# A change to a kernel

A Trainium2 kernel in raw Bass. Each change is traced through the code before it is run; then its result is given, and at the end why.

## The inputs

From the reference program:

~~~python
D_MODEL = 1024
BATCH = 1
SEQ = 512
DEPTH = 1
DEC_BATCH = 8
DEC_SEQ = 4
PAST_LEN = 2048
PAGE_SIZE = 128
D_MIX = D_MODEL
D_HGRN = D_MIX // 2
H_HGRN = 4
DK_HGRN = D_HGRN // H_HGRN
DV_HGRN = D_HGRN // H_HGRN
D_FOX = D_MIX - D_HGRN
H_FOX = 8
DH_FOX = D_FOX // H_FOX
D_FF = 2816
CHUNK_HGRN = 64
Q_BLOCK = 128
EPS = 1e-6
TINY = 1e-30
NEG = -1e30
D_IN = 4 * D_HGRN + 3 * D_FOX + H_FOX
kernel_name = 'hymba_hgrn2_fox_macaron_step'
_drawn_inputs = setup_inputs
def setup_inputs(seed: int = 0) -> dict:
    key = jax.random.key(seed)
    ks = jax.random.split(key, 24)
    n_pages = PAST_LEN // PAGE_SIZE
    n_used = DEC_BATCH * n_pages
    n_pool = n_used + max(1, n_used // 4)
    nrm = jax.random.normal
    f32 = jnp.float32
    page_table = jax.random.permutation(ks[0], n_pool)[:n_used].reshape(DEC_BATCH, n_pages).astype(jnp.int32)
    return {
        'x_prompt': nrm(ks[1], (BATCH, SEQ, D_MODEL), f32),
        'x_sample': nrm(ks[2], (DEC_BATCH, DEC_SEQ, D_MODEL), f32),
        'cache_k': nrm(ks[3], (DEPTH, n_pool, PAGE_SIZE, H_FOX, DH_FOX), f32),
        'cache_v': nrm(ks[4], (DEPTH, n_pool, PAGE_SIZE, H_FOX, DH_FOX), f32),
        'cache_logf': jax.nn.log_sigmoid(3.0 + nrm(ks[5], (DEPTH, n_pool, PAGE_SIZE, H_FOX), f32)),
        'state_hgrn': 0.5 * nrm(ks[6], (DEPTH, DEC_BATCH, H_HGRN, DK_HGRN, DV_HGRN), f32),
        'page_table': page_table,
        'norm_ffn1': 1.0 + 0.02 * nrm(ks[7], (DEPTH, D_MODEL), f32),
        'ffn1_w_in': nrm(ks[8], (DEPTH, D_MODEL, 2 * D_FF), f32) * D_MODEL ** -0.5,
        'ffn1_w_out': nrm(ks[9], (DEPTH, D_FF, D_MODEL), f32) * D_FF ** -0.5,
        'norm_mix': 1.0 + 0.02 * nrm(ks[10], (DEPTH, D_MODEL), f32),
        'w_in_mix': nrm(ks[11], (DEPTH, D_MODEL, D_IN), f32) * D_MODEL ** -0.5,
        'hgrn_lb': nrm(ks[12], (DEPTH, D_HGRN), f32),
        'fox_f_bias': 3.0 + 0.5 * nrm(ks[13], (DEPTH, H_FOX), f32),
        'hgrn_out_gain': 1.0 + 0.02 * nrm(ks[14], (DEPTH, D_HGRN), f32),
        'fox_out_gain': 1.0 + 0.02 * nrm(ks[15], (DEPTH, D_FOX), f32),
        'w_out_mix': nrm(ks[16], (DEPTH, D_MIX, D_MODEL), f32) * D_MIX ** -0.5,
        'norm_ffn2': 1.0 + 0.02 * nrm(ks[17], (DEPTH, D_MODEL), f32),
        'ffn2_w_in': nrm(ks[18], (DEPTH, D_MODEL, 2 * D_FF), f32) * D_MODEL ** -0.5,
        'ffn2_w_out': nrm(ks[19], (DEPTH, D_FF, D_MODEL), f32) * D_FF ** -0.5,
        'norm_final': 1.0 + 0.02 * nrm(ks[20], (D_MODEL,), f32),
    }
def setup_inputs(seed=0):
    import zlib
    import numpy as np
    out = dict(_drawn_inputs(seed))
    spreads = {}
    factors = {'norm_ffn1': 4.959,
     'hgrn_out_gain': 8.0,
     'fox_out_gain': 5.144,
     'norm_ffn2': 8.0,
     'norm_final': 2.963}
    for name, (base, spread) in spreads.items():
        noise = np.random.default_rng([zlib.crc32(name.encode()), seed]).standard_normal(out[name].shape)
        drawn = base * np.exp(spread * noise) if base else spread * noise
        out[name] = __import__('jax').numpy.asarray(drawn.astype(out[name].dtype))
    for name, factor in factors.items():
        out[name] = (out[name] * factor).astype(out[name].dtype)
    return out
~~~

## The kernel

This version passes the check below. Parts that the changes do not touch are left out, as marked.

~~~python
from contextlib import ExitStack
import numpy as np
import concourse.bass as bass
from concourse import mybir
F32 = mybir.dt.float32
F32R = mybir.dt.float32r
I32 = mybir.dt.int32
U8 = mybir.dt.uint8
ACT = mybir.ActivationFunctionType
ALU = mybir.AluOpType
AX_X = mybir.AxisListType.X
ds = bass.ds
P = 128
# ... lines 14 to 17 left out
SEQ = 512
DB, DS_ = 8, 4
NS = DB * DS_
T = SEQ + NS
HALF = T // 2
TT = SEQ // P
D_FF = 2816
KD = D // P
KF = D_FF // P
CHUNKS = (12, 10)
H_HG, H_FX, DH = 4, 8, 64
D_HG = D_FX = 512
D_IN = 4 * D_HG + 3 * D_FX + H_FX
MIX_TILES = (4 * D_HG + 3 * D_FX) // P
PAGES, PAGE, N_POOL = 16, 128, 160
PAST = PAGES * PAGE
UC = 2 * P
SLOT = max(CHUNKS) * UC
SCALE = DH ** -0.5
assert sum(CHUNKS) == KF and all(c % 2 == 0 for c in CHUNKS) and SEQ % P == 0
def build(nc, io):
    y_prompt, y_sample, k_prompt, v_prompt, lf_prompt, s_prompt, k_sample, v_sample, lf_sample, s_sample = io["outs"]
    ctx = ExitStack()
    with ctx:
        ROW = 4 * T
# ... lines 43 to 48 left out
        def at(name, shape, dt, offset):
            size = int(np.prod(shape[1:])) * (1 if dt == U8 else 4)
            assert offset + size <= END, (name, offset + size, END)
            return nc.alloc_sbuf_tensor_at(name, shape, dt, offset=offset)
        top = [C0]
        def const(name, shape, dt=F32):
            t = at(name, shape, dt, top[0])
            top[0] += (int(np.prod(shape[1:])) * (1 if dt == U8 else 4) + 31) // 32 * 32
            return t
# ... lines 58 to 66 left out
        pT = at("mix_projT", [P, MIX_TILES, T], F32, Z0 + 2 * KD * ROW)
# ... lines 68 to 83 left out
        RSTD_AT = top[0]
# ... lines 85 to 89 left out
        MS_AT = top[0]
# ... lines 91 to 93 left out
        root = sq
        y_warm = at("act_warm_out", [P, 1], F32, MS_AT)
        ident = const("ident", [P, P])
# ... lines 97 to 102 left out
        ps = ctx.enter_context(nc.psum_tensor("ps", [P, 8, 512], F32))
# ... lines 104 to 157 left out
        Y_ROWS = [slice(0, P)] * TT + [slice(P - NS, P)]
# ... lines 159 to 166 left out
        T_G, T_F, T_I, T_Q, T_FQ, T_FK, T_FV = (4 * n for n in range(7))
# ... lines 168 to 210 left out
        def mix_prologue(dve):
# ... lines 212 to 228 left out
            nc.vector.tensor_tensor(lb[:, :], hg_lb[:, :], hg_lb[:, :], ALU.subtract).then_inc(lb_step, 1)
# ... lines 230 to 234 left out
            nc.vector.tensor_tensor(lb[:, :], lb[:, :], lb[:, :], ALU.subtract).then_inc(lb_step, 1)
            dve.wait_ge(lb_step, 5)
            nc.vector.tensor_scalar(one_lb[:, :], lb[:, :], -1.0, 1.0, ALU.mult, ALU.add).then_inc(lb_step, 1)
        def make_mix_consts(pool):
# ... lines 239 to 270 left out
            nc.gpsimd.affine_select(two_heads[:, :].rearrange("p (a c) -> p a c", c=DH), two_heads[:, :].rearrange(
                "p (a c) -> p a c", c=DH), pattern=[[DH, 2], [0, DH]], compare_op=ALU.is_ge, fill=0.0, base=DH - 1,
# ... lines 273 to 278 left out
        class Steps:
            def __init__(self, name, steps):
                self.sem, self.steps = sem(name), steps.split()
            def after(self, step, turn=0):
                return turn * len(self.steps) + (self.steps.index(step) + 1)
        SETS, SET_PAGES = 4, 4
        HP = PAGE // 2
        K_RING, V_RING = 3, 6
        HEAD_AT = [2 + 9 * i for i in range(H_HG)]
        FOX_AT = 43
        UNIT_TILES = ((0, 1), (2,), (3,))
# ... lines 290 to 296 stand in the diff
        def unit_at(u):
            return FOX_AT + u + u // 6
        def value_turn(b, half, k):
            if b == DB - 1:
                return 8 * b + (9 if half == 0 else 11) + k // 2
            return 8 * b + (9 if half == 0 else 13) + k
# ... lines 303 to 321 left out
        M_AT = [RING + n * 4 * SLOT for n in range(6)]
        G_AT = [a + 4 * KD * UC for a in M_AT]
        class Area:
            def __init__(self, start, size):
                self.top, self.end = start, start + size
            def take(self, name, shape, dt=F32):
                t = at(name, shape, dt, self.top)
                self.top += (int(np.prod(shape[1:])) * 4 + 31) // 32 * 32
                assert self.top <= self.end, (name, self.top - self.end)
                return t
        def row(n):
            return Z0 + n * ROW
# ... lines 334 to 336 left out
        area = Area(M_AT[4], 4 * KD * UC)
        d_sfx = [area.take(f"d_suffix{n}", [P, 4 * PAGE]) for n in range(2)]
        d_p = area.take("d_prob", [P, 4 * PAGE])
        tmp = area.take("mix_tmp", [P, SEQ])
        area = Area(M_AT[5], 4 * KD * UC)
        d_pT = [area.take(f"d_probT{n}", [P, 2, 4, 2 * NR]) for n in range(2)]
        d_o = area.take("d_out", [P, D_FX])
        d_q = [area.take(f"d_queries{n}", [P, NJ * (NR + 2)]) for n in range(2)]
        d_pn = area.take("d_prob_new", [NR, NS])
        d_pTn = [area.take("d_probT_new0", [3 * NS, P], F32R), const("d_probT_new1", [3 * NS, P], F32R)]
        fx_z, fx_t, fx_lf = (at(f"forget_{n}", [H_FX, T], F32, a)
                             for n, a in (("z", RSTD_AT), ("t", MS_AT), ("log", SUMSQ_AT)))
        fx_cum = ffT
        lf_nat = const("lf_nat", [P, TT + 1, H_FX])
        area = Area(row(0), 8 * ROW)
        h_K = [area.take(f"h_k{n}", [P, SEQ]) for n in range(2)]
        h_Q = [area.take(f"h_q{n}", [P, SEQ]) for n in range(2)]
# ... lines 354 to 360 stand in the diff
        h_S = at("h_states", [P, TT, P], F32, MS_AT)
        area = Area(row(8), 4 * ROW)
        s_S0 = area.take("s_states", [P, H_HG, DB // 2, P])
        s_o = area.take("s_out", [P, P])
        area = Area(row(12), 4 * ROW)
        s_vw = [area.take(f"s_v_wide{n}", [3 * NS, DB // 2, P], F32R) for n in range(2)]
        s_v = area.take("s_v_nat", [3 * NS, H_HG * P], F32R)
        s_kn = area.take("s_k_nat", [3 * NS, H_HG * P], F32R)
        s_y = area.take("s_y", [P, P])
        LATER_AT = top[0]
        d_later = const("d_later_pages", [P, P])
        s_K = at("s_k", [P, H_HG * NS], F32, LATER_AT)
        s_Q = const("s_q", [P, H_HG * NS])
        s_T2, s_T4 = const("s_totals2", [P, H_HG * NS // 2]), const("s_totals4", [P, H_HG * NS // 4])
        s_sc = const("s_scores", [2 * NS, H_HG * NS])
        s_ss, s_ms, s_r, s_t = (const(f"s_norm_{n}", [P, 1]) for n in ("sum", "mean", "root", "step"))
# ... lines 377 to 384 stand in the diff
        prob = [area.take(f"prob{j}", [P, SEQ]) for j in range(2)]
        probT = [area.take(f"probT{j}", [P, SEQ]) for j in range(2)]
        fx_nmax, fx_sum = (area.take(f"fx_{n}", [P, 2, TT]) for n in ("neg_max", "sum"))
        fx_inv = area.take("fx_inv", [P, TT])
        fn_ss, fn_ms, fn_r, fn_t = (area.take(f"fx_norm_{n}", [P, TT, 2]) for n in ("sum", "mean", "root", "step"))
        oF = pT
        fs_q, fs_m, fs_r = (at(f"sample_norm_{n}", [P, NJ, NS], F32, row(2 * KD + T_I) + 4 * P * n) for n in range(3))
# ... lines 392 to 395 left out
        HIGHS, NEW = slice(0, 3 * NS), slice(2 * NR, 3 * NR)
# ... lines 397 to 417 left out
        h_pe = Steps("hg_pe", "vt kt state out yt")
        h_act = Steps("hg_act", "near0 near1 near2 near3 v kn sq0 sq1 sq2 sq3 ln root y0 y1 y2 y3")
        hS_step, hn_v, hfin = sem("hg_state_step"), sem("hg_norm_v"), sem("hg_final")
        S_stored, Sn_stored = sem("S_stored"), sem("Sn_stored")
# ... lines 422 to 430 left out
        aug_const = sem("aug_const")
        q_staged, k_staged = sem("q_staged"), sem("k_staged_s")
        head_rows = sem("head_rows")
        mask_wide = sem("mask_wide")
        fs_done, fs_max, fs_exp = (sem(n) for n in ("fs_done", "fs_max", "fs_exp"))
# ... lines 436 to 469 left out
        def later_pages_tensor(pe):
            pe.wait_ge(lf_scan, H_FX + 1)
            pe.wait_ge(mix_consts, 1)
            pe.matmul(LATER, d_later[:, :], d_tot[:, :], start=True, stop=True, skip_group_check=True).then_inc(tot_done, 1)
# ... lines 474 to 476 left out
        def suffix_vector(dve):
            dve.wait_ge(lf_scan, H_FX + 2)
            nc.vector.tensor_tensor(d_inc[:, :, :], d_tot[:, :].rearrange("p (h o) -> p h o", o=1)
                                    .to_broadcast([P, H_FX, PAGE]), d_inc[:, :, :], ALU.subtract).then_inc(suf_ready, 1)
# ... lines 481 to 578 left out
        def mix_stores_waited(sp):
# ... lines 580 to 583 left out
            sp.wait_ge(S_stored, 16 * H_HG)
# ... lines 585 to 603 left out
        def levels_tensor(pe, x):
            def blocks(lhs, rhs, level):
                reach = 2 ** max(level - NEAR, 0)
                for c in range(TT):
                    for g in range(4):
# ... lines 609 to 614 left out
                        mm = pe.matmul(ps[g * NS:(g + 1) * NS, B_L, out], lhs[:, k], rhs[:, q], start=True, stop=True,
                                       skip_group_check=True)
# ... lines 617 to 630 left out
        def heads_tensor(pe, x):
            for i in range(H_HG):
                n = x - HEAD_AT[i]
                if n == 6:
# ... lines 635 to 638 left out
                    mm.then_inc(h_pe.sem, 1)
                if n == 7:
# ... lines 641 to 644 left out
                    mm.then_inc(h_pe.sem, 1)
                if n == 8:
                    pe.wait_ge(h_act.sem, h_act.after("kn", i))
                    for c in range(TT):
                        mm = pe.matmul(ps[:, B_C, c * P:(c + 1) * P], h_kn[:, c, :], h_v[:, c, :], start=True, stop=True,
                                       skip_group_check=True)
                    mm.then_inc(h_pe.sem, 1)
                if n == 10:
# ... lines 653 to 655 left out
                    for c in range(TT):
                        o = ps[:, B_C, c * P:(c + 1) * P]
                        mm = pe.matmul(o, h_sc[i % 2][:, c * P:(c + 1) * P], h_v[:, c, :], start=True, stop=(c == 0),
                                       skip_group_check=True)
                        if c:
                            mm = pe.matmul(o, h_Q[i % 2][:, c * P:(c + 1) * P], h_S[:, c - 1, :], start=False, stop=True,
                                           skip_group_check=True)
                    mm.then_inc(h_pe.sem, 1)
                if n == 13:
# ... lines 665 to 667 left out
                    mm.then_inc(h_pe.sem, 1)
        def states_tensor(pe, x):
            def went(step):
                return s_pe.sem, 1
            def cross(hb, step, free):
                pe.wait_ge(s_dve.sem, s_dve.after(free))
                pe.wait_ge(S0_landed[hb], 16 * H_HG)
                for h in range(H_HG):
                    mm = pe.matmul(ps[h * NS:(h + 1) * NS, B_D, :], s_Q[:, h * NS:(h + 1) * NS],
                                   s_S0[:, h, :, :].rearrange("k b v -> k (b v)"), start=True, stop=True,
                                   skip_group_check=True)
                mm.then_inc(*went(step))
# ... lines 680 to 683 left out
            if x == 1:
                pe.wait_ge(s_act.sem, s_act.after("v"))
                pe.wait_ge(s_dve.sem, s_dve.after("q"))
                for h in range(H_HG):
                    s = slice(h * NS, (h + 1) * NS)
                    pe.matmul(ps[0:NS, B_D, h * NS:(h + 1) * NS], s_K[:, s], pT[:, T_Q + h, SEQ:T], start=True, stop=True,
                              skip_group_check=True)
                    mm = pe.matmul(ps[0:NS, B_D, P + h * NS:P + (h + 1) * NS], s_K[:, s], s_Q[:, s], start=True, stop=True,
                                   skip_group_check=True)
                mm.then_inc(*went("lv0"))
            if x == 3:
                pe.wait_ge(s_dve.sem, s_dve.after("t2"))
                for h in range(H_HG):
                    s = slice(h * NS, (h + 1) * NS)
                    mm = pe.matmul(ps[0:NS, B_D, h * NS:(h + 1) * NS], s_K[:, s], s_Q[:, s], start=True, stop=True,
                                   skip_group_check=True)
# ... lines 700 to 713 left out
            for hb in range(2):
                h = x - STATE_AT[hb]
                if 0 <= h < H_HG:
# ... lines 717 to 723 left out
                    pe.matmul(ps[:, B_D, :], s_kn[:, h * P:(h + 1) * P],
                              s_vw[h % 2][:, :, :].rearrange("t b v -> t (b v)"), start=True, stop=True,
                              skip_group_check=True).then_inc(*went(f"st{hb}{h}"))
            if x == 13:
                pe.wait_ge(s_dve.sem, s_dve.after("S03"))
                pe.wait_ge(s_act.sem, s_act.after("sc"))
                for h in range(H_HG):
                    mm = pe.matmul(ps[h * NS:(h + 1) * NS, B_D, 0:P], s_sc[:, h * NS:(h + 1) * NS],
                                   s_v[0:2 * NS, h * P:(h + 1) * P].bitcast(F32), start=True, stop=True,
                                   skip_group_check=True)
# ... lines 734 to 736 left out
            if x == 29:
                pe.wait_ge(s_act.sem, s_act.after("y"))
                pe.wait_ge(s_dve.sem, s_dve.after("S13"))
                pe.transpose(ps[:, B_D, 0:P], s_y[:, :], ident[:, :]).then_inc(*went("y"))
            c = x - KV_AT
            if 0 <= c < 2 * TT + 1:
                if c:
                    pe.wait_ge(kv_copied, c)
                else:
                    pe.wait_ge(s_dve.sem, s_dve.after("gain"))
                src, i = (T_FK, c) if c < TT + 1 else (T_FV, c - TT - 1)
                n = N_TOK[i]
# ... lines 749 to 754 stand in the diff
                    continue
# ... lines 756 to 772 stand in the diff
                h, r = divmod(u, 3)
                tiles = UNIT_TILES[r]
                if x == unit_at(u) + 3:
                    pe.wait_ge(fpt_copied, u + 1)
                    if r == 0:
                        if h:
# ... lines 779 to 782 left out
                    for t in tiles:
                        for s in range(t + 1):
                            for g in range(4):
                                rows = slice(g * NS, (g + 1) * NS)
                                mm = pe.matmul(ps[rows, B_C, t * DH:(t + 1) * DH],
                                               probT[u % 2][:, k * P + g * NS:k * P + (g + 1) * NS],
                                               v_nat[:, s, h * DH:(h + 1) * DH], start=(s == 0), stop=(s == t),
                                               skip_group_check=True)
# ... lines 791 to 840 left out
        def rows_tensor(pe, x):
            b, i = divmod(x, 8)
            if x == 3:
                pe.wait_ge(dc_step, 1)
                pe.wait_ge(fx_step, 6)
                pe.matmul(ps[:, B_M, M_CUM:M_CUM + NS], d_e8[:, :], fx_cum[:, SEQ:T], start=True, stop=True,
                          skip_group_check=True)
# ... lines 848 to 905 left out
        def products_tensor(pe, x):
            def scores(y, k):
# ... lines 908 to 910 left out
                for q in range(2):
                    g = 2 * half + q
                    c0 = (k * SET_PAGES + 2 * q) * HP
                    keys = d_kT[:, y % 2, :, c0:c0 + 2 * HP].rearrange("p r (m c) -> p m r c", c=HP)
                    mm = pe.matmul(ps[g * NR:(g + 1) * NR, B_S, pp * 2 * PAGE:(pp + 1) * 2 * PAGE],
                                   d_q[b % 2][:, j * NR:(j + 1) * NR], keys, start=(j == 0), stop=(j == NJ - 1),
                                   skip_group_check=True)
                mm.then_inc(qk_done, 1)
            def values(w, b, half, k):
# ... lines 920 to 925 left out
                for q in range(2):
                    g = 2 * (1 - half) + q
                    out = ps[g * NR:(g + 1) * NR, B_O, :]
                    pe.matmul(out, d_pT[b % 2][:, half, k, q * NR:(q + 1) * NR], src[:, q, :], start=(k == 0),
                              stop=(k == 3), skip_group_check=True).then_inc(pv_done, 1)
# ... lines 931 to 984 left out
        def heads_scalar(act, x):
            for i in range(H_HG):
                n = x - HEAD_AT[i]
                if n == 7:
                    act.wait_ge(h_pe.sem, h_pe.after("vt", i))
                    if i:
                        act.wait_ge(h_pe.sem, h_pe.after("out", i - 1))
                    nc.scalar.activation(h_v[:, :, :].rearrange("p c v -> p (c v)"), ps[:, B_C, :], ACT.Copy)\
                        .then_inc(h_act.sem, 1)
                if n == 8:
                    act.wait_ge(h_pe.sem, h_pe.after("kt", i))
                    if i:
                        act.wait_ge(h_pe.sem, h_pe.after("yt", i - 1))
                    nc.scalar.activation(h_kn[:, :, :].rearrange("p c v -> p (c v)"), ps[:, B_C, :], ACT.Copy)\
                        .then_inc(h_act.sem, 1)
                if n == 11:
                    act.wait_ge(h_pe.sem, h_pe.after("out", i))
                    for c in range(TT):
                        nc.scalar.activation(h_kn[:, c, :], ps[:, B_C, c * P:(c + 1) * P], ACT.Square,
                                             accum_out=h_ss[:, c:c + 1]).then_inc(h_act.sem, 1)
                if n == 12:
                    act.wait_ge(hn_v, 4 * i + 1)
                    nc.scalar.activation(h_r[:, :], h_ms[:, :], ACT.Ln).then_inc(h_act.sem, 1)
                    act.wait_ge(h_act.sem, h_act.after("ln", i))
                    nc.scalar.activation(h_r[:, :], h_r[:, :], ACT.Exp, scale=-0.5).then_inc(h_act.sem, 1)
                if n == 13:
                    act.wait_ge(hn_v, 4 * i + 4)
                    for c in range(TT):
                        nc.scalar.activation(h_kn[:, c, :], ps[:, B_C, c * P:(c + 1) * P], ACT.Copy,
                                             scale=h_r[:, c:c + 1]).then_inc(h_act.sem, 1)
        def states_scalar(act, x):
# ... lines 1016 to 1041 left out
            if x == 22:
                act.wait_ge(s_dve.sem, s_dve.after("sum"))
# ... lines 1044 to 1053 left out
            if 0 <= c < 2 * TT + 1:
# ... lines 1055 to 1062 left out
                nc.scalar.activation(dst, ps[0:n, B_D, :], ACT.Copy).then_inc(kv_copied, 1)
        def near_scalar(act, x):
            for i in range(H_HG):
                n = x - HEAD_AT[i]
                if n == NEAR:
                    act.wait_ge(hp_done, 8 * i + NEAR + 1)
                    for g in range(4):
                        rows = slice(g * NS, (g + 1) * NS)
                        nc.scalar.activation(h_sc[i % 2][rows, :].rearrange("p (c q) -> p c q", c=TT)[:, :, rows],
                                             h_near[rows, :, :], ACT.Copy).then_inc(h_act.sem, 1)
        def wide_scalar(act, x):
            def wide(hb, h):
# ... lines 1075 to 1078 left out
                for b in range(DB // 2):
                    one = nc.scalar.activation(s_vw[h % 2][:, b, :], s_v[:, h * P:(h + 1) * P].bitcast(F32), ACT.Copy,
                                               scale=bmask4[0:3 * NS, hb * 4 + b:hb * 4 + b + 1])
                one.then_inc(s_act.sem, 1)
            for hb in range(2):
# ... lines 1084 to 1088 left out
                    wide(hb, 0)
                    wide(hb, 1)
                if n == 3:
                    wide(hb, 2)
                if n == 4:
# ... lines 1094 to 1107 stand in the diff
                    n = sum(t + 1 for t in UNIT_TILES[u % 3]) * P
                    act.wait_ge(fpt_done, u + 1)
                    if u >= 2:
                        act.wait_ge(fpv_done, u - 1)
                    nc.scalar.activation(probT[u % 2][:, 0:n], ps[:, B_D, 0:n], ACT.Copy).then_inc(fpt_copied, 1)
            for j in range(NJ):
                if x == NORM_AT[j] + 7:
                    act.wait_ge(fn_T, j + 1)
                    nc.scalar.activation(o_hi[:, H_HG + j, 0:SEQ], ps[:, B_D, :], ACT.Copy, scale=fx_gain[:, j:j + 1])\
                        .then_inc(fn_hi, 1)
        def fox_exp_scalar(act, x):
            for u in range(UNITS):
                if x == unit_at(u) + 1:
                    h, r = divmod(u, 3)
                    c0 = 0
# ... lines 1123 to 1132 left out
        def fox_scalar(act, x):
            for j in range(NJ):
# ... lines 1135 to 1145 left out
                if n == 2:
# ... lines 1147 to 1149 left out
                    nc.scalar.activation(fn_r[:, :, :], fn_r[:, :, :], ACT.Exp, scale=-0.5).then_inc(fn_a, 1)
        def keys_scalar(act, x):
            if x < 2 * DB * SETS:
                act.wait_ge(kT_done, 2 * x + 2)
                for k in range(2 if x < KEYS_BY_SCALAR else 1):
                    if x >= 2:
                        act.wait_ge(qk_done, 2 * (x - 1))
                    nc.scalar.activation(d_kT[:, x % 2, k, :], ps[:, B_KT + k, :], ACT.Copy).then_inc(kc_act, 1)
        def decode_scalar(act, x):
            b, i = divmod(x, 8)
            def query(b):
# ... lines 1161 to 1163 left out
                for p in range(2):
                    half = slice(p * DH, (p + 1) * DH)
                    dst = d_q[b % 2][half, :].rearrange("k (j c) -> k j c", j=NJ)[:, :, p:p + NR:H_FX]
                    nc.scalar.activation(dst, pT[half, T_FQ:T_FQ + NJ, SEQ + b * DS_:SEQ + (b + 1) * DS_], ACT.Copy,
                                         scale=SCALE).then_inc(dq_done, 1)
# ... lines 1169 to 1179 left out
            def copy_probsT(b, half):
# ... lines 1181 to 1183 left out
                nc.scalar.activation(d_pT[b % 2][:, half, :, :].rearrange("s p r -> s (p r)"),
                                     ps[:, B_M, M_PT:M_PT + 8 * NR], ACT.Copy).then_inc(pt_copied[half], 1)
# ... lines 1186 to 1188 left out
            def copy_out(b, half):
# ... lines 1190 to 1193 left out
                nc.scalar.activation(d_o[rows, :], ps[rows, B_O, :], ACT.Copy).then_inc(oc_done[half], 1)
# ... lines 1195 to 1211 left out
            if i == 4 and 1 <= b <= DB:
                act.wait_ge(dd_step, b)
                nc.scalar.activation(d_sm[:, 3:4], d_sm[:, 2:3], ACT.Exp, scale=-1.0).then_inc(de_done, 1)
# ... lines 1215 to 1221 left out
        def mix_scalar(act, split_hi):
            act.preload_act_table_set("natural_log_exp_and_others")
            for x in range(TURNS):
# ... lines 1225 to 1238 left out
                if 43 <= x < 47:
# ... lines 1240 to 1243 left out
                    nc.scalar.activation(o_hi[:, i, :], pT[:, T_G + i, :], ACT.Copy).then_inc(hh_hi, 1)
# ... lines 1245 to 1255 left out
                if x == 71:
# ... lines 1257 to 1259 left out
                    nc.scalar.activation(fs_r[:, :, :], fs_r[:, :, :], ACT.Exp, scale=-0.5).then_inc(fs_a, 1)
                if x == 72:
                    act.wait_ge(fs_v, 7)
                    nc.scalar.activation(o_hi[:, H_HG:KD, SEQ:T], oF[:, T_FV:T_FV + NJ, SEQ:T], ACT.Copy).then_inc(fn_hi, 1)
# ... lines 1264 to 1267 left out
        def forget_vector(dve, x):
            if x == 2:
                dve.wait_ge(fx_step, 4)
                nc.vector.scalar_tensor_tensor(fx_lf[:, :], fx_z[:, :], 0.0, fx_t[:, :], ALU.min,
                                               ALU.subtract).then_inc(fx_step, 1)
# ... lines 1273 to 1308 left out
        def levels_vector(dve, x):
# ... lines 1310 to 1316 left out
            for i in range(H_HG):
# ... lines 1318 to 1326 left out
                elif 0 <= n < NL:
# ... lines 1328 to 1344 left out
                    elif n == NEAR:
                        far(i, slice(0, NS), slice(NS, 2 * NS))
                        far(i, slice(2 * NS, 3 * NS), slice(3 * NS, P)).then_inc(hp_done, 1)
                    else:
                        far(i, slice(0, P // 2), slice(P // 2, P)).then_inc(hp_done, 1)
# ... lines 1350 to 1353 left out
        def head_query_vector(dve, i):
            nc.vector.tensor_tensor(h_Q[i % 2][:, :], mix_tile(T_Q, i, cols=slice(0, SEQ)),
                                    mix_tile(T_F, i, cols=slice(0, SEQ)), ALU.mult).then_inc(hq_upd, 1)
        def heads_vector(dve, x):
            for i in range(H_HG):
# ... lines 1359 to 1362 left out
                if n == 9:
                    dve.wait_ge(h_pe.sem, h_pe.after("state", i))
                    dve.wait_ge(hT_upd, NL * i + NL)
                    if i:
                        dve.wait_ge(S_stored, 16 * i)
# ... lines 1368 to 1375 left out
                if n == 11:
                    dve.wait_ge(h_act.sem, h_act.after("sq3", i))
                    nc.vector.tensor_scalar(h_ms[:, :], h_ss[:, :], 1.0 / P, EPS, ALU.mult, ALU.add).then_inc(hn_v, 1)
                if n == 12:
                    dve.wait_ge(h_act.sem, h_act.after("root", i))
                    nc.vector.tensor_tensor(h_t[:, :], h_r[:, :], h_r[:, :], ALU.mult).then_inc(hn_v, 1)
# ... lines 1382 to 1387 left out
                if n == 14:
                    dve.wait_ge(h_pe.sem, h_pe.after("yt", i))
# ... lines 1390 to 1403 left out
        def states_vector(dve, x):
            def own(step):
                dve.wait_ge(s_dve.sem, s_dve.after(step))
# ... lines 1407 to 1421 left out
            def masked(hb):
                nc.vector.tensor_tensor(tmp[:, :].rearrange("p (b v) -> p b v", v=P),
                                        ps[:, B_D, :].rearrange("p (b v) -> p b v", v=P),
                                        bmask4[:, hb * 4:hb * 4 + 4].rearrange("p (b o) -> p b o", o=1)
                                        .to_broadcast([P, DB // 2, P]), ALU.mult).then_inc(s_dve.sem, 1)
# ... lines 1427 to 1480 left out
            if x == 28:
                dve.wait_ge(s_act.sem, s_act.after("root"))
# ... lines 1483 to 1489 left out
            if x == 30:
                went("gain", "y")
                three = s_F[:, :].rearrange("p (h t) -> p h t", h=H_HG)
                nc.vector.tensor_tensor(three, ps[:, B_D, 0:P].rearrange("p (h t) -> p h t", h=H_HG),
                                        hg_gain[:, :].rearrange("p (h o) -> p h o", o=1).to_broadcast([P, H_HG, NS]),
                                        ALU.mult).then_inc(s_dve.sem, 1)
                own("gain")
# ... lines 1497 to 1511 stand in the diff
                    h, r = divmod(u, 3)
                    c0 = 0
                    for t in UNIT_TILES[r]:
                        c1 = c0 + (t + 1) * P
                        dve.wait_ge(fs_done, TT * h + UNIT_TILES[r][-1] + 1)
                        if u == 0:
                            dve.wait_ge(mask_wide, 2)
                        nc.vector.tensor_tensor_reduce(ps[:, B_L, c0:c1], ps[:, B_L, c0:c1], fx_mask[:, SEQ - (c1 - c0):SEQ], -1.0,
                                                       -NEG, ALU.add, ALU.min, fx_nmax[:, h % 2, t:t + 1]).then_inc(fs_max, 1)
                        c0 = c1
        def fox_vector(dve, x):
            for h in range(H_FX):
                if x == unit_at(3 * h + 2) + 4:
# ... lines 1525 to 1528 left out
                    nc.vector.tensor_tensor(o_nat[:, :, h * DH:(h + 1) * DH],
                                            ps[:, B_C, 0:TT * DH].rearrange("p (t d) -> p t d", d=DH),
                                            fx_inv[:, :].rearrange("p (t o) -> p t o", o=1).to_broadcast([P, TT, DH]),
                                            ALU.mult).then_inc(fo_scaled, 1)
            for j in range(NJ):
                n = x - NORM_AT[j]
                if n == 1:
                    dve.wait_ge(fn_sq, j + 1)
                    nc.vector.tensor_reduce(fn_ss[:, :, :].rearrange("p t a -> p (t a)"),
                                            norm_squares(j).rearrange("p (a d) -> p a d", d=DH), AX_X, ALU.add).then_inc(fn_v, 1)
# ... lines 1539 to 1652 left out
        def mix_vector(dve, split_lo):
# ... lines 1654 to 1658 left out
            for x in range(TURNS):
# ... lines 1660 to 1693 left out
                if x == 71:
                    dve.wait_ge(oF_done, 2 * DB)
                    dve.wait_ge(fs_done, 4 * (H_FX - 1))
# ... lines 1697 to 1701 left out
            nc.vector.tensor_scalar(flat_m, ps[:, B_L, 0:NJ * NS], 1.0 / DH, EPS, ALU.mult, ALU.add).then_inc(fs_v, 1)
# ... lines 1703 to 1715 left out
            dve.wait_ge(fn_hi, NJ - 1)
            nc.vector.tensor_tensor(o_lo[:, H_HG:KD, SEQ:T], o, o_hi[:, H_HG:KD, SEQ:T].bitcast(F32), ALU.subtract)\
                .then_inc(fn_lo, 1)
            fox_vector(dve, LAST_NORM + 1)
            fox_lo_vector(dve, LAST_NORM)
# ... lines 1721 to 1738 stand in the diff
                nc.gpsimd.tensor_scalar(near[:, 4:5], near[:, 0:1], near[:, 1:2], near[:, 2:3], op, op).then_inc(done, 1)
                pool.wait_ge(done, 10 * b - 5)
                nc.gpsimd.tensor_scalar(near[:, 5:6], near[:, 4:5], near[:, 3:4], None, op).then_inc(done, 1)
                pool.wait_ge(done, 10 * b - 4)
                for g in range(4):
# ... lines 1744 to 1757 left out
        def mix_gpsimd(pool):
            pool.wait_ge(ff_done, 1)
            for n in range(2):
                nc.gpsimd.memset(d_q[n][:, :], 0.0).then_inc(d_zero, 1)
                nc.gpsimd.tensor_scalar(d_pTn[n][:, :], ident[HIGHS, :], 0.0, None, ALU.mult).then_inc(d_zero, 1)
# ... lines 1763 to 1765 left out
            for x in range(TURNS):
                groups_gpsimd(pool, x)
                for hb in range(2):
                    if x == STATE_AT[hb] + 6:
                        for h in range(H_HG):
                            states_out(pool, hb, h)
# ... lines 1772 to 1801 stand in the diff
                src = (io["x_prompt"][0, X_ROW[i]:X_ROW[i + 1], :] if X_ROW[i] < SEQ else
                       io["x_sample"].rearrange("b t d -> (b t) d"))
                sp.dma_start(x_nat[0:X_N[i], i, :], src).then_inc(x_landed[i], 16)
            for i in range(3):
                load_x(i)
            def small_loads():
# ... lines 1808 to 1876 left out
        def _(pe):
# ... lines 1878 to 1883 left out
            def transpose_x(i):
# ... lines 1885 to 1894 left out
                if i == 0:
                    pe.wait_ge(gain_rows_landed, 16 * 4)
                    pe.transpose(ps[:, 0, 0:4 * KD], gain_rows[:, :], ident[0:4 * KD, 0:4 * KD]).then_inc(xt_done, 1)
# ... lines 1898 to 2049 left out
            for i in range(TT + 1):
                mm = pe.matmul(ps[:, 7, i:i + 1], sumsq[:, Y_COLS[i]], ones[:, 0:1], start=True, stop=True,
                               skip_group_check=True)
# ... lines 2053 to 2064 left out
        def _(act):
# ... lines 2066 to 2088 left out
            def ffn(f, p0, stage):
                q0 = f * KF
                for c, (kt, pairs) in enumerate(zip(CHUNKS, (IN_A, IN_B))):
# ... lines 2092 to 2107 left out
                    for i in range(KD // 4):
                        for j in range(2):
# ... lines 2110 to 2117 left out
                            if end:
# ... lines 2119 to 2122 left out
                                for d in two:
                                    if d < KD - 1:
                                        nc.scalar.activation(x_gained[:, d, :], xT[:, d, :], ACT.Copy,
                                                             scale=gains[:, 3, d:d + 1]).then_inc(xg_ready, 1)
                    p0 += KD // 4
            def next_input(stage, d0):
                f = 0 if stage < 2 else 1
                for d in range(d0, d0 + 2):
                    act.wait_ge(x_ready, KD * (stage - 1) + d + 1)
                    nc.scalar.activation(n_hi[f][:, d, :], xT[:, d, :], ACT.Copy,
                                         scale=gains[:, stage, d:d + 1]).then_inc(nhi_ready, 1)
# ... lines 2134 to 2201 left out
            for i in range(TT + 1):
                act.wait_ge(yt_done[0], i + 1)
                nc.scalar.activation(y_nat[Y_ROWS[i], i, 0:512], ps[Y_ROWS[i], 2 * (i % TT), :], ACT.Copy,
                                     scale=y_rstd[Y_ROWS[i], i:i + 1]).then_inc(y_copied[0], 1)
# ... lines 2206 to 2428 left out
~~~

## The check

Each version is built for the chip and then run in the instruction-level simulator with its race detector on. The run must end, and the outputs must be finite and agree with the reference within bounds. A version can fail by a data race, a semaphore race, a deadlock, NaN or inf, wrong values, a read of memory that it has not written, or a refusal by the build. The simulator fills memory that was never written with NaN and refuses most reads of bytes that still belong to an earlier tile.

## Change 1, to the kernel above

~~~diff
--- before.py
+++ after.py
@@ -290,7 +290,7 @@
         UNITS = H_FX * len(UNIT_TILES)
         TURNS = 73
         KEYS_BY_SCALAR = 36
-        AUG_Q, AUG_K, AUG = slice(64, 64 + H_FX), slice(96, 96 + H_FX), 96 + H_FX
+        CUM_HI, CUM_LO = slice(64, 64 + H_FX), slice(96, 96 + H_FX)
         B_KT, B_S, B_O, B_M, B_L, B_C, B_D = 0, 2, 3, 4, 5, 6, 7
         M_NEW, M_CUM, M_LF, M_PT, M_PTN, M_OUT = 0, 0, 64, 0, 256, 0
         NR = DS_ * H_FX
@@ -354,7 +354,7 @@
         h_T = area.take("h_totals", [P, SEQ])
         h_v = area.take("h_values", [P, TT, P])
         h_sc = [area.take(f"h_scores{n}", [P, SEQ]) for n in range(2)]
-        h_ss, h_ms, h_r, h_t = (area.take(f"h_norm_{n}", [P, TT]) for n in ("sum", "mean", "root", "step"))
+        h_ss, h_ms, h_r, h_t = (const(f"h_norm_{n}", [P, TT]) for n in ("sum", "mean", "root", "step"))
         s_F = area.take("s_f", [P, H_HG * NS])
         h_near = const("h_near_scores", [P, TT, NS])
         h_kn = at("h_k_nat", [P, TT, P], F32, RSTD_AT)
@@ -377,8 +377,11 @@
         v_nat = at("v_nat", [P, TT, D_FX], F32, row(8))
         k_st = [at(f"k_staged{n}", [P, D_FX], F32, row(12) + n * 4 * D_FX) for n in range(4)]
         area = Area(row(2 * KD + T_I), 4 * ROW)
-        q_aug = [area.take(f"q_aug{j}", [AUG, SEQ]) for j in range(2)]
-        k_aug = [area.take(f"k_aug{j}", [AUG, SEQ]) for j in range(2)]
+        q_one = [area.take(f"q_hi_hi{j}", [P, SEQ], F32R) for j in range(2)]
+        k_one = [area.take(f"k_hi_lo{j}", [P, SEQ], F32R) for j in range(2)]
+        q_two = [at(f"q_lo_pick{j}", [P, SEQ], F32R, (row(7), RSTD_AT)[j]) for j in range(2)]
+        k_two = [at(f"k_hi_cum{j}", [P, SEQ], F32R, (row(6), MS_AT)[j]) for j in range(2)]
+        cum_hi = at("cum_hi", [H_FX, SEQ], F32R, row(2 * KD + T_Q) + 12 * SEQ)
         area = Area(row(2 * KD + T_F), 4 * ROW)
         o_nat = area.take("o_nat", [P, TT, D_FX])
         area = Area(row(2 * KD + T_Q), 4 * ROW)
@@ -749,6 +752,10 @@
                 for q in range(4):
                     mm = pe.transpose(ps[0:n, B_D, q * P:(q + 1) * P], pT[:, src + q, i * P:i * P + n], ident[:, :])
                 mm.then_inc(kvt_done, 1)
+        def stage_turn(h):
+            return (FOX_AT - 2, FOX_AT)[h] if h < 2 else unit_at(3 * (h - 2) + 2) + 1
+        def rows_through(h):
+            return 3 * (h + 1) + (h + 1) // 2
         def fox_scores_tensor(pe, x):
             for u in range(UNITS):
                 if x != unit_at(u):
@@ -756,17 +763,21 @@
                 h, r = divmod(u, 3)
                 j = h % 2
                 if r == 0:
-                    pe.wait_ge(q_staged, h + 1)
-                    pe.wait_ge(k_staged, h + 1)
-                    pe.wait_ge(head_rows, 2 * h + 2)
+                    if h < 2:
+                        pe.wait_ge(aug_const, 4 * h + 5)
+                    pe.wait_ge(q_staged, 2 * h + 2)
+                    pe.wait_ge(k_staged, 3 * h + 3)
+                    pe.wait_ge(head_rows, rows_through(h))
                 if u:
                     pe.wait_ge(fs_exp, TT * h + UNIT_TILES[r][0])
                 else:
                     pe.wait_ge(hp_done, 8 * H_HG)
                 c0 = 0
                 for t in UNIT_TILES[r]:
-                    pe.matmul(ps[:, B_L, c0:c0 + (t + 1) * P], q_aug[j][:, t * P:(t + 1) * P], k_aug[j][:, 0:(t + 1) * P],
-                              start=True, stop=True, skip_group_check=True).then_inc(fs_done, 1)
+                    out, q, k = ps[:, B_L, c0:c0 + (t + 1) * P], slice(t * P, (t + 1) * P), slice(0, (t + 1) * P)
+                    pe.matmul(out, q_one[j][:, q], k_one[j][:, k], start=True, stop=False, skip_group_check=True)
+                    pe.matmul(out, q_two[j][:, q], k_two[j][:, k], start=False, stop=True, skip_group_check=True)\
+                        .then_inc(fs_done, 1)
                     c0 += (t + 1) * P
         def fox_values_tensor(pe, x):
             for u in range(UNITS):
@@ -1094,14 +1105,15 @@
                     wide(hb, 3)
         def fox_stage_scalar(act, x):
             for h in range(H_FX):
-                if x == (FOX_AT - 2 if h < 2 else unit_at(3 * (h - 2) + 2) + 1):
+                if x == stage_turn(h):
                     j = h % 2
                     if h < 2:
-                        act.wait_ge(aug_const, 8)
+                        act.wait_ge(h_pe.sem, h_pe.after("vt", H_HG - 1))
                     else:
                         act.wait_ge(fs_done, 4 * (h - 1))
-                    nc.scalar.activation(q_aug[j][0:DH, :], pT[j * DH:(j + 1) * DH, T_FQ + h // 2, 0:SEQ], ACT.Copy,
-                                         scale=SCALE).then_inc(q_staged, 1)
+                    for half in range(2):
+                        nc.scalar.activation(q_one[j][half * DH:(half + 1) * DH, :], pT[j * DH:(j + 1) * DH, T_FQ + h // 2, 0:SEQ],
+                                             ACT.Copy, scale=SCALE).then_inc(q_staged, 1)
         def fox_copy_scalar(act, x):
             for u in range(UNITS):
                 if x == unit_at(u) + 3:
@@ -1497,15 +1509,28 @@
                 g = pT[:, T_G:T_G + H_HG, SEQ:T]
                 nc.vector.tensor_tensor(g, g, three, ALU.mult).then_inc(s_dve.sem, 1)
         def fox_stage_vector(dve, x):
+            for j in range(2):
+                if x == stage_turn(j) + 1:
+                    dve.wait_ge(aug_const, 4 * j + 4)
+                    nc.vector.scalar_tensor_tensor(k_two[j][CUM_LO, :], fx_cum[:, 0:SEQ], -1.0, cum_hi[:, :].bitcast(F32), ALU.mult,
+                                                   ALU.subtract).then_inc(aug_const, 1)
             for h in range(H_FX):
-                if x == (FOX_AT - 2 if h < 2 else unit_at(3 * (h - 2) + 2) + 1):
-                    j = h % 2
+                j = h % 2
+                half, other = slice(j * DH, (j + 1) * DH), slice(DH, P)
+                k = pT[half, T_FK + h // 2, 0:SEQ]
+                if x == stage_turn(h):
                     if h < 2:
-                        dve.wait_ge(aug_const, 8)
+                        dve.wait_ge(h_pe.sem, h_pe.after("vt", H_HG - 1))
                     else:
                         dve.wait_ge(fs_done, 4 * (h - 1))
-                    nc.vector.tensor_copy(k_aug[j][0:DH, :], pT[j * DH:(j + 1) * DH, T_FK + h // 2, 0:SEQ])\
+                    nc.vector.tensor_copy(k_one[j][half, :], k).then_inc(k_staged, 1)
+                    dve.wait_ge(k_staged, 3 * h + 1)
+                    nc.vector.tensor_tensor(k_one[j][other, :], k, k_one[j][half, :].bitcast(F32), ALU.subtract)\
                         .then_inc(k_staged, 1)
+                if x == stage_turn(h) + 1:
+                    dve.wait_ge(q_staged, 2 * h + 2)
+                    nc.vector.scalar_tensor_tensor(q_two[j][0:DH, :], pT[half, T_FQ + h // 2, 0:SEQ], SCALE,
+                                                   q_one[j][half, :].bitcast(F32), ALU.mult, ALU.subtract).then_inc(k_staged, 1)
         def fox_max_vector(dve, x):
             for u in range(UNITS):
                 if x == unit_at(u) + 1:
@@ -1721,18 +1746,19 @@
             fox_vector(dve, LAST_NORM + 3)
             fox_lo_vector(dve, LAST_NORM + 7)
         def head_turn(h):
-            return FOX_AT - 4 if h < 2 else unit_at(3 * (h - 2) + 2) + 1
+            return stage_turn(h)
         def groups_gpsimd(pool, x):
             b, i = divmod(x, 8)
             def combine(col, n, op, done):
                 near, over = d_gather[n], d_all[n]
-                if x > FOX_AT - 5:
-                    pool.wait_ge(aug_const, 8)
+                for j in range(2):
+                    if x > stage_turn(j):
+                        pool.wait_ge(aug_const, 4 * j + 4)
                 if x > FOX_AT - 3:
                     pool.wait_ge(mask_wide, 2)
                 heads = sum(x > head_turn(h) for h in range(H_FX))
                 if heads:
-                    pool.wait_ge(head_rows, 2 * heads)
+                    pool.wait_ge(head_rows, rows_through(heads - 1))
                 for g in range(4):
                     nc.gpsimd.tensor_copy(near[:, g:g + 1], col[g * NR:(g + 1) * NR, :]).then_inc(done, 1)
                 pool.wait_ge(done, 10 * b - 6)
@@ -1772,30 +1798,43 @@
                 if x == STATE_AT[0] + 8:
                     pool.wait_ge(Sn_stored, 16 * H_HG)
                     states_in(pool, 1)
-                if x == FOX_AT - 5:
-                    pool.wait_ge(h_pe.sem, h_pe.after("vt", H_HG - 1))
-                    for j in range(2):
-                        nc.gpsimd.memset(q_aug[j][:, :], 0.0).then_inc(aug_const, 1)
-                        nc.gpsimd.memset(k_aug[j][:, :], 0.0).then_inc(aug_const, 1)
-                    pool.wait_ge(aug_const, 4)
-                    for j in range(2):
-                        nc.gpsimd.tensor_copy(q_aug[j][AUG_Q, :], fx_cum[:, 0:SEQ]).then_inc(aug_const, 1)
-                        nc.gpsimd.tensor_scalar(k_aug[j][AUG_K, :], fx_cum[:, 0:SEQ], -1.0, None, ALU.mult)\
-                            .then_inc(aug_const, 1)
+                for j in range(2):
+                    if x == stage_turn(j):
+                        zero = ident[DH:P, 0:1].to_broadcast([DH, SEQ])
+                        pool.wait_ge(mask_wide, 2)
+                        if j == 0:
+                            pool.wait_ge(h_pe.sem, h_pe.after("out", H_HG - 1))
+                            nc.gpsimd.tensor_scalar(cum_hi[:, :], fx_cum[:, 0:SEQ], -1.0, None, ALU.mult).then_inc(aug_const, 1)
+                        else:
+                            pool.wait_ge(h_pe.sem, h_pe.after("yt", H_HG - 1))
+                            pool.wait_ge(S_stored, 16 * H_HG)
+                            pool.wait_ge(aug_const, 5)
+                        nc.gpsimd.tensor_scalar(k_two[j][DH:P, :], zero, 0.0, None, ALU.mult).then_inc(aug_const, 1)
+                        nc.gpsimd.tensor_scalar(q_two[j][DH:P, :], zero, 0.0, None, ALU.mult).then_inc(aug_const, 1)
+                        pool.wait_ge(aug_const, 4 * j + 3)
+                        nc.gpsimd.tensor_copy(k_two[j][CUM_HI, :], cum_hi[:, :].bitcast(F32)).then_inc(aug_const, 1)
+                        pool.wait_ge(aug_const, 4 * j + 4)
                 if x == FOX_AT - 3:
                     pool.wait_ge(hp_done, 8 * H_HG)
                     pool.wait_ge(s_dve.sem, s_dve.after("lv1"))
-                    pool.wait_ge(head_rows, 4)
                     nc.gpsimd.memset(fx_mask[:, 0:SEQ - P], 0.0).then_inc(mask_wide, 1)
                     nc.gpsimd.tensor_copy(fx_mask[:, SEQ - P:SEQ], neg_mask[:, :]).then_inc(mask_wide, 1)
+                    pool.wait_ge(mask_wide, 2)
                 for h in range(H_FX):
-                    if x == (FOX_AT - 4 if h < 2 else unit_at(3 * (h - 2) + 2) + 1):
+                    if x == head_turn(h):
+                        j = h % 2
+                        half = slice(j * DH, (j + 1) * DH)
                         if h >= 2:
                             pool.wait_ge(fs_done, 4 * (h - 1))
                             pool.wait_ge(mask_wide, 2)
+                            pool.wait_ge(head_rows, rows_through(h - 1))
                         picked = ident[0:H_FX, h:h + 1].to_broadcast([H_FX, SEQ])
-                        nc.gpsimd.tensor_copy(k_aug[h % 2][AUG_Q, :], picked).then_inc(head_rows, 1)
-                        nc.gpsimd.tensor_copy(q_aug[h % 2][AUG_K, :], picked).then_inc(head_rows, 1)
+                        nc.gpsimd.tensor_copy(q_two[j][CUM_HI, :], picked).then_inc(head_rows, 1)
+                        nc.gpsimd.tensor_copy(q_two[j][CUM_LO, :], picked).then_inc(head_rows, 1)
+                        pool.wait_ge(head_rows, rows_through(h - 1) + 2)
+                        for out in (k_two, k_one)[:j + 1]:
+                            nc.gpsimd.tensor_copy(out[j][0:DH, :], pT[half, T_FK + h // 2, 0:SEQ]).then_inc(head_rows, 1)
+                        pool.wait_ge(head_rows, rows_through(h))
         @block.sync
         def _(sp):
             def load_x(i):
~~~

### Trace

1. The diff, hunk by hunk.
- 290: `AUG_Q, AUG_K, AUG` become `CUM_HI` (partitions 64:72) and `CUM_LO` (96:104).
- 354: `h_ss, h_ms, h_r, h_t` move from the `row(0)` area to `const`, 4 × 32 B.
- 377: `q_aug`, `k_aug` give way to F32R tiles `q_one`, `k_one` (T_I rows), `q_two` (`row(7)`, `RSTD_AT`), `k_two` (`row(6)`, `MS_AT`) and `cum_hi`.
- 752: new `stage_turn`, `rows_through`.
- 763: TensorE waits on `aug_const`, `q_staged`, `k_staged`, `head_rows`; two matmuls per tile into `B_L`.
- 1105: ScalarE writes both halves of `q_one`; two `q_staged` increments a head.
- 1509: VectorE writes `k_two[CUM_LO]`, `k_one`, `q_two[0:DH]`; increments `aug_const`, `k_staged`.
- 1746: `head_turn` and the waits in `combine`.
- 1798: GpSimd writes `cum_hi`, zeros, `k_two[CUM_HI]`, picks and k copies; old memsets and the wait `head_rows >= 4` go.

2. Addresses. `ROW` = 4 × 544 = 2176 B. The T_I area takes 4 × 2048 = 8192 of 8704 B, which fits. In the `row(0)` area `h_K`, `h_Q`, `h_T`, `h_v` fill 0 to 12288, `h_sc[0]` 12288 to 14336, `h_sc[1]` 14336 to 16384, and `s_F` now 16384 to 16896. `k_two[0]` at `row(6)` covers 13056 to 15104, over both `h_sc`. `q_two[0]` at `row(7)` covers 15232 to 17280, over `h_sc[1]` and `s_F`. `cum_hi` sits 6144 B into the T_Q area, on `probT[1]`. `q_two[1]` lies on `h_kn`, `k_two[1]` on `h_S`.

3. Turns. `stage_turn` gives 41, 43, then `unit_at(2)+1` = 46 for h=2, 49 for h=3, and `unit_at(17)+1` = 63 for h=7. `HEAD_AT[3]` = 29, so head 3's `out` is at turn 39 and `yt` at 42. GpSimd j=1 at turn 43 waits for `yt`, issued by TensorE at 42, ahead of unit 0 at 43. Head 1's scores (turn 46) need VectorE's turn-44 writes, which need GpSimd's turn 43. No cycle appears in these turns.

4. `aug_const`. GpSimd j=0: `cum_hi` 1, zeros 2 and 3, wait 3, copy 4. VectorE waits 4 and gives 5. GpSimd j=1 waits 5, zeros give 6 and 7, `4*j+3` = 7, copy gives 8. VectorE waits 8 and gives 9. TensorE waits `4*h+5` = 5 and 9. Can 5 come from another increment? GpSimd's sixth stands behind `pool.wait_ge(aug_const, 5)`, so each count has one source.

5. `head_rows`. `rows_through` gives 3, 7, 10, 14, up to 28 for h=7; even heads make 3 increments, odd heads 4. `rows_through(-1)` = 0, so h=0 waits 2, then 3; h=1 waits 5, then 7. Each wait is met only when all issued increments have landed. The removed `head_rows >= 4` guarded copies that now come after the mask and its own `mask_wide >= 2`. The counts agree.

6. `q_staged` and `k_staged`. TensorE waits `2*h+2` and `3*h+3`. VectorE per head: copy 3h+1, subtract 3h+2, `q_two` 3h+3 a turn later. Head 0 uses turns 41 and 42, head 1 turns 43 and 44, head 2 turns 46 and 47, so heads never interleave. The Trainium skill, "PSUM — Partial Sum Buffer", calls the ScalarE and VectorE queues strict FIFO. For h ≥ 2 the overwrite waits `fs_done >= 4*(h-1)`, the end of head h−2's four tiles. The counts close.

7. Partitions of `k_one`. `half` is 0:64 for j=0 and 64:128 for j=1; `other` is `slice(DH, P)` for both. Does every row that TensorE reads get its intended value?
- j=0: VectorE writes hi to 0:64 and `k - hi` to 64:128. Against `q_one` (q_hi twice) this gives q_hi·k_hi + q_hi·k_lo.
- j=1: VectorE writes hi to 64:128, waits `k_staged >= 4`, then writes `k - k_one[1][64:128]` in place to 64:128. Rows 0:64 come from GpSimd: `(k_two, k_one)[:j + 1]` includes `k_one` for j=1. So again hi in 0:64 and lo in 64:128.
The two engines write disjoint rows, and TensorE waits on both counters. All 128 rows are written.

8. The second matmul. `q_two[0:64]` holds q_lo and `k_two[0:64]` k_hi. Rows 64:72 give pick × (−cum)hi, rows 96:104 pick × (−cum − hi), and the rest are zero. The sum is q·k·SCALE − cum_k. The old +cum_q term is gone; it is constant along a score row, and `fx_nmax` takes the row extreme of the masked scores, so the softmax cancels it. The exponential's lines are left out.

9. Accumulation. Tile 0 opens and closes columns 0:128 before tile 1's `start=True` at 128:384. The Trainium skill, "PSUM — Partial Sum Buffer", states that a first matmul clears the bank's bits but not its data, and that matmuls complete in program order. Tile 0's finished sum stays.

10. Operands. In the `k_two[j][CUM_LO]` instruction both inputs, `fx_cum` and `cum_hi`, are 8-row tensors from partition 0. `k` with `k_one[j][half]`, and `pT[half]` with `q_one[j][half]`, start together at 0 or 64, which is why `half` is used. Outputs start at 0, 64 or 96. GpSimd touches no PSUM. F32R outputs from GpSimd and F32R matmuls already occur with `d_pTn` and `s_kn`; on F32R matmuls of 128 to 512 columns the Trainium skill does not say more.

11. Reuse of `h_sc`, `h_kn`, `h_S`. GpSimd j=0 waits for head 3's `out`, the last matmul reading `h_sc`. VectorE's `q_two[0][0:DH]` at turn 42 follows its wait `aug_const >= 4` in the same turn, which is behind that. For j=1, GpSimd waits `yt` and `S_stored >= 64`, and VectorE at turn 44 follows `aug_const >= 8`. These close.

12. `cum_hi` on `probT[1]`. The T_Q rows were read by `head_query_vector` before `out`, and by the x==1 matmul. ScalarE first writes `probT[1]` for u=1 at turn 47, while VectorE reads `cum_hi` at turn 44. Is that ordered? ScalarE waits `fpt_done >= 2`; the transposes follow the exponentials, which follow `fs_max` of u=1, made by VectorE at turn 45, after turn 44 in its queue. The transpose waits are left out; the dataflow demands that chain.

13. `s_F` under `q_two[0]`. VectorE writes `three` (in `s_F`) at x==30, then reads it in `tensor_tensor(g, g, three)` with an increment of `s_dve.sem`. GpSimd zeroes `q_two[0][64:128]` at turn 41. Its printed waits are `s_dve "lv1"`, `hp_done >= 32`, `mask_wide` and `out` of head 3. `hp_done` reaches 32 through VectorE's levels for head 3, beyond turn 30, and `out` depends on VectorE's turn-38 state step. Queue order places those increments after the `s_F` read, but no printed wait names that read's own increment. VectorE's own write at turn 42 has the same gap. Whether `s_F` is read later is in lines left out.

14. Weighing. Semaphore counts, rows, accumulation and arithmetic all agree. No fault is certain. The possible one is a race on reused bytes. The riskiest new access is GpSimd's zeroing of `q_two[0]` over `h_sc[1]` and `s_F`; `pool.wait_ge(h_pe.sem, h_pe.after("out", H_HG - 1))` closes `h_sc` directly and `s_F` through VectorE's order. A refusal over F32R operands ranks second. The forecast is a pass, with a data race the likeliest alternative.

Verdict before the run: it passes the check (chance of passing: 60 in 100).

### Result

The version passed the check. It also gave the right result on a Trainium2 chip.

## Why change 1 passed

A near version read memory that it had not written, or went out of bounds:

~~~text
RuntimeError: Attempt to read data for sbuf tensor h_norm_root_159 (id: 115) accessed memory that's potentially conflicting with
  - q_lo_pick0_191 (line 52, 
~~~

From that version to this one:

~~~diff
--- before.py
+++ after.py
@@ -355,5 +355,5 @@
         h_v = area.take("h_values", [P, TT, P])
         h_sc = [area.take(f"h_scores{n}", [P, SEQ]) for n in range(2)]
-        h_ss, h_ms, h_r, h_t = (area.take(f"h_norm_{n}", [P, TT]) for n in ("sum", "mean", "root", "step"))
+        h_ss, h_ms, h_r, h_t = (const(f"h_norm_{n}", [P, TT]) for n in ("sum", "mean", "root", "step"))
         s_F = area.take("s_f", [P, H_HG * NS])
         h_near = const("h_near_scores", [P, TT, NS])
~~~

The weakest place is the reuse of the `row(0)` area by `q_two[0]`, named `q_lo_pick0`, at `row(7)`: bytes 15232 to 17280.

In the near version the four `h_norm` tiles are taken from that area after `h_sc[1]`, at 16384, 16416, 16448 and 16480. So `h_r` (`h_norm_root`) lies inside `q_lo_pick0`, the two names in the message. GpSimd zeroes `q_two[0][DH:P, :]` at `stage_turn(0)` = 41, and its latest wait on head 3 is `h_pe.after("out", H_HG - 1)`, turn 39. Head 3's norm runs later: with `HEAD_AT[3]` = 29, `h_r` is written and read at n == 12 (turn 41) and read as `scale=h_r[:, c:c + 1]` at n == 13 (turn 42). Which of these reads failed is not named.

The rule comes from the message and the check: most reads of bytes last written under another tile's name are refused, and this one was. The line `const(f"h_norm_{n}", [P, TT])` keeps it by moving the tiles out. `s_F` then sits at 16384 to 16896, and its last printed use is at turn 30. Before the change the only printed tiles on `row(7)` were those of the `row(0)` area itself: `h_sc[1]`, the `h_norm` tiles and `s_F`. On a chip the near version would likely corrupt head 3's norm (not run).

The trace in hindsight. Step 2 decided it: the address sum without the `h_norm` tiles left only `h_sc[1]` and `s_F` under `q_two[0]`, and step 11 closed `h_sc` with the `out` wait. The trace listed the move to `const` in step 1 but never asked why it was needed, so head 3's reads of `h_r` at turns 41 and 42 went unnamed. Step 12 rested on left-out transpose waits, step 8 on the left-out exponential, and step 13 on left-out uses of `s_F`. The result settles these for the check: no race was reported on `s_F` or `cum_hi`, and the build accepted the F32R operands. The chip run gave the right result.

To carry over. When a new tile is placed with `at` over an existing area, add up the bytes of every tile in that range, the small statistic tiles included. Compare the turn of each one's last read with the wait in front of the new tile's first write.
